# A change to a kernel

A Trainium2 kernel in Tile for eight cores. Each change is traced through the code before it is run; then its result is given, and at the end why.

## The inputs

From the reference program:

~~~python
D_MODEL = 1024
BATCH = 1
SEQ = 128
DEPTH = 2
DEC_BATCH = 1
DEC_SEQ = 256
PAST_LEN = 128
GRID_W = 64
N_HEADS = 8
N_KV_HEADS = 2
HEAD_DIM = 64
ATTN_W = N_HEADS * HEAD_DIM
KV_W = N_KV_HEADS * HEAD_DIM
POOL_WINDOWS = (2, 4, 8, 16)
POOL_GROUPS = len(POOL_WINDOWS)
POOL_GROUP_W = 128
POOL_W = POOL_GROUPS * POOL_GROUP_W
A_IN_W = ATTN_W + 2 * KV_W + POOL_W
MIX_W = ATTN_W + POOL_W
CONV_W = D_MODEL
CONV_K = 3
PEER_HEADS = 8
PEER_NKEYS = 128
PEER_EXPERTS = PEER_NKEYS * PEER_NKEYS
PEER_TOPK = 16
PEER_DK = 128
PEER_BLOCK = 128
Q_BLOCK = 128
ROPE_THETA = 10000.0
N_ATTN_LAYERS = (DEPTH + 1) // 2
N_CONV_LAYERS = DEPTH // 2
EPS = 1e-6
kernel_name = "hybrid_diffusion_attn_pool_conv_peer_step"
_drawn_inputs = setup_float32
def setup_float32(seed: int = 0) -> dict:
    key = jax.random.key(0)
    ks = jax.random.split(key, 24)
    def nrm(k, shape, s):
        return jax.random.normal(k, shape, jnp.float32) * s
    D = D_MODEL
    return {
        "x_prompt": nrm(ks[0], (BATCH, SEQ, D), 1.0),
        "x_sample": nrm(ks[1], (DEC_BATCH, DEC_SEQ, D), 1.0),
        "cache_k": nrm(ks[2], (DEC_BATCH, N_ATTN_LAYERS, PAST_LEN, N_KV_HEADS, HEAD_DIM), 1.0),
        "cache_v": nrm(ks[3], (DEC_BATCH, N_ATTN_LAYERS, PAST_LEN, N_KV_HEADS, HEAD_DIM), 1.0),
        "c": nrm(ks[4], (DEC_BATCH, D), 1.0),
        "c_ctx": nrm(ks[5], (D,), 1.0),
        "mod_w": nrm(ks[6], (DEPTH, D, 6 * D), 0.5 * D ** -0.5),
        "mod_b": nrm(ks[7], (DEPTH, 6 * D), 0.02),
        "norm1_g": 1.0 + nrm(ks[8], (DEPTH, D), 0.02),
        "norm2_g": 1.0 + nrm(ks[9], (DEPTH, D), 0.02),
        "a_in_w": nrm(ks[10], (N_ATTN_LAYERS, D, A_IN_W), D ** -0.5),
        "a_out_w": nrm(ks[11], (N_ATTN_LAYERS, MIX_W, D), MIX_W ** -0.5),
        "q_norm_g": 1.0 + nrm(ks[12], (N_ATTN_LAYERS, HEAD_DIM), 0.02),
        "k_norm_g": 1.0 + nrm(ks[13], (N_ATTN_LAYERS, HEAD_DIM), 0.02),
        "pool_w": nrm(ks[14], (N_ATTN_LAYERS, POOL_GROUPS, POOL_GROUP_W, POOL_GROUP_W), POOL_GROUP_W ** -0.5),
        "pool_scale": 0.5 + nrm(ks[15], (N_ATTN_LAYERS, POOL_W), 0.1),
        "c_in_w": nrm(ks[16], (N_CONV_LAYERS, D, 3 * CONV_W), D ** -0.5),
        "c_conv_w": nrm(ks[17], (N_CONV_LAYERS, CONV_K, CONV_W), CONV_K ** -0.5),
        "c_out_w": nrm(ks[18], (N_CONV_LAYERS, CONV_W, D), CONV_W ** -0.5),
        "peer_wq": nrm(ks[19], (DEPTH, D, PEER_HEADS * 2 * PEER_DK), D ** -0.5),
        "peer_subkeys": nrm(ks[20], (DEPTH, 2, PEER_NKEYS, PEER_DK), PEER_DK ** -0.5),
        "peer_u": nrm(ks[21], (DEPTH, PEER_EXPERTS, D), D ** -0.5),
        "peer_v": nrm(ks[22], (DEPTH, PEER_EXPERTS, D), 0.5),
        "final_g": 1.0 + nrm(ks[23], (D,), 0.02),
    }
def setup_float32(seed=0):
    import zlib
    import numpy as np
    out = dict(_drawn_inputs(seed))
    spreads = {}
    factors = {'cache_k': 3.857,
     'cache_v': 3.38,
     'norm1_g': 2.959,
     'norm2_g': 3.024,
     'q_norm_g': 8.0,
     'k_norm_g': 2.819,
     'final_g': 2.918}
    for name, (base, spread) in spreads.items():
        noise = np.random.default_rng([zlib.crc32(name.encode()), seed]).standard_normal(out[name].shape)
        drawn = base * np.exp(spread * noise) if base else spread * noise
        out[name] = __import__('jax').numpy.asarray(drawn.astype(out[name].dtype))
    for name, factor in factors.items():
        out[name] = (out[name] * factor).astype(out[name].dtype)
    return out
def setup_inputs():
    return {k: jnp.asarray(v).astype(jnp.bfloat16) for k, v in setup_float32(0).items()}
~~~

## The kernel

This version passes the check below. Parts that the changes do not touch are left out, as marked.

~~~python
import numpy as np
from concourse import mybir, bass
from concourse.kernels.custom_comms.mesh import tile_mesh_einops_device
BF = mybir.dt.bfloat16
F32 = mybir.dt.float32
F16 = mybir.dt.float16
I32 = mybir.dt.int32
OP = mybir.AluOpType
AF = mybir.ActivationFunctionType
AX = mybir.AxisListType
SH = ("core_a", "core_b", "hbm")
GROUPS = [list(range(8))]
EPS = 1e-6
# ... lines 14 to 55 left out
    for g, win in enumerate((2, 4, 8, 16)):
# ... lines 57 to 64 left out
def _body(tc, ins, outs):
    nc = tc.nc
    V, S, P, T = nc.vector, nc.scalar, nc.gpsimd, nc.tensor
# ... lines 68 to 70 left out
    NT = (16, 32)
    NA = (128, 256)
    A, B = 0, 1
# ... lines 74 to 83 left out
    with tc.sbuf_pool(name="sb", bufs=1) as sb, \
# ... lines 85 to 87 left out
        def pt(shape, dt, tag, name):
            return ps.tile(shape, dt, tag=tag, name=name, bufs=banks[tag])
        crow = sb.tile([16, 128], BF, name="crow")
        nc.sync.dma_start(out=crow[0:8, :], in_=ins["c_ctx"].rearrange("(k p) -> k p", p=128))
        S.dma_start(out=crow[8:16, :], in_=ins["c"][0].rearrange("(k p) -> k p", p=128))
# ... lines 93 to 102 left out
        m0 = m0p.__enter__()
# ... lines 104 to 109 left out
        def uvt(name):
            return sb.tile([128, 2048], BF, name=name, tag="uv", bufs=16)
# ... lines 112 to 122 left out
        one_a = sb.tile([128, 1], F32, name="one_a")
        V.memset(one_a[:], 0.0)
        warm = sb.tile([128, 1], F32, name="warm")
        S.activation(warm[:], one_a[:], AF.Exp)
        ident = sb.tile([128, 128], BF, name="ident")
        V.memset(ident[:], 0.0)
        P.affine_select(ident[:], ident[:], pattern=[[-1, 128]], compare_op=OP.not_equal, fill=1.0, base=0,
                        channel_multiplier=1)
        identh = sb.tile([128, 128], F16, name="identh")
        V.tensor_copy(identh[:], ident[:])
        ones = sb.tile([128, 128], BF, name="ones")
        V.memset(ones[:], 1.0)
        nrange = sb.tile([128, 1], F32, name="nrange")
        V.memset(nrange[:], -VAL_RANGE / 2)
        def preload(func):
            S.activation(warm[:], one_a[:], func)
        cp_ = pt([128, 16], BF, "tr", "cp_")
        T.transpose(cp_[:], crow[:], ident[0:16, 0:16])
        cvec = sb.tile([128, 16], F32, name="cvec")
        V.tensor_copy(cvec[:], cp_[:])
        sg = sb.tile([128, 16], F32, name="sg")
        S.activation(sg[:], cvec[:], AF.Exp, scale=-1.0)
        V.tensor_scalar(sg[:], sg[:], 1.0, None, OP.add)
        V.reciprocal(sg[:], sg[:])
        sc = sb.tile([128, 8, 2], F16, name="sc")
        V.tensor_tensor(sc[:].rearrange("p k s -> p s k"), cvec[:].rearrange("p (s k) -> p s k", s=2),
                        sg[:].rearrange("p (s k) -> p s k", s=2), OP.mult)
        vp = pt([128, 128], BF, "tr", "vp")
        T.transpose(vp[:], vrow[:], ident[:])
        vec = sb.tile([128, 128], F32, name="vec")
# ... lines 153 to 155 left out
        V.tensor_scalar(vec[:, rows["n1"]:rows["fg"] + 8], vec[:, rows["n1"]:rows["fg"] + 8], 32.0, None, OP.mult)
        def rsq(out, in_, n):
            w = in_.shape[-1]
            v = wk.tile([128, w], F32, name="rsv", tag=f"rsv{w}")
            V.tensor_scalar(v[:], in_, n * EPS, None, OP.add)
            S.activation(v[:], v[:], AF.Sqrt)
            V.reciprocal(out, v[:])
        mods, late = {}, {}
        def modulation(l, modw):
            mp = pt([128, 6, 2], F32, "sc", f"mp{l}")
            for m in range(6):
                for k in range(8):
                    T.matmul(mp[:, m, :], lhsT=modw[m // 2][:, k, (m % 2) * 128:(m % 2) * 128 + 128], rhs=sc[:, k, :],
                             start=(k == 0), stop=(k == 7))
            mine = sb.tile([128, 6, 2], F32, name=f"mine{l}")
            late["mine"] = V.tensor_tensor(mine[:], mp[:],
                            vcol("mod_b", 6 * l, 6 * l + 6).unsqueeze(2).to_broadcast([128, 6, 2]), OP.add)
            ma = sb.tile([128, 8, 12], F32, name=f"ma{l}")
            exch(ma[:], mine[:].rearrange("p m s -> p (m s)"), repeat="R p f -> S p R f")
            return ma
        def modulation_b(l, ma):
            mv = ma[:].rearrange("p r (m s) -> p (r m) s", s=2).rearrange("p (t k) s -> p t k s", k=8)
            sca = sb.tile([128, 2, 8, 2], F32, name=f"sca{l}")
            for n, key in ((0, "n1"), (1, "n2")):
                i = V.scalar_tensor_tensor(sca[:, n], mv[:, 3 * n + 1], 1.0,
                                       vcol(key, 8 * l, 8 * l + 8).unsqueeze(2).to_broadcast([128, 8, 2]),
                                       OP.add, OP.mult)
            mods[l] = (mv, sca)
            return i
        def mvec(l, t, s):
            mv, sca = mods[l]
            src = sca[:, t // 3] if t % 3 == 1 else mv[:, t]
            return src[:, :, s:s + 1].to_broadcast([128, 8, NT[s]])
        preload(AF.Sqrt)
        ss = m0.tile([128, 3], F32, name="ss")
# ... lines 191 to 204 stand in the diff
        rope = m0.tile([128, 2, 2, 64], F32, name="rope")
        nc.sync.dma_start(out=rope[:], in_=rope_c[:])
        ckv = m0.tile([128, 2, 64], BF, name="ckv")
        nc.sync.dma_start(out=ckv[:, 0, :], in_=ins["cache_k"][0, 0, :, 0, :])
        nc.sync.dma_start(out=ckv[:, 1, :], in_=ins["cache_v"][0, 0, :, 0, :])
        band = m0.tile([128, 640], F16, name="band")
        nc.sync.dma_start(out=band[:], in_=band_c[bass.ds(pid // 2, 1)].rearrange("a p f -> (a p) f"))
        poolw = m0.tile([128, 64], BF, name="poolw")
        nc.sync.dma_start(out=poolw[:], in_=ins["pool_w"][0, 0])
        pscb = m0.tile([128, 1], BF, name="pscb")
        nc.sync.dma_start(out=pscb[64:128, :], in_=ins["pool_scale"].rearrange("a p -> p a"))
        xo = m0.tile([48, 1024], BF, name="xo")
        nc.sync.dma_start(out=xo[0:16, :], in_=ins["x_prompt"][0, bass.ds(pid * 16, 16), :])
        nc.sync.dma_start(out=xo[16:48, :], in_=ins["x_sample"][0, bass.ds(pid * 32, 32), :])
        for t in (1, 2, 0):
            junk = m0.tile([128, 1024], BF, name="junk", tag="junk", bufs=2)
# ... lines 221 to 226 stand in the diff
                hp = pt([128, 2, 384], F16, ("tr", "tr", "sc", "g")[k // 2], f"hp{k}")
            hps.append(hp[:, k % 2, :])
        for t in (1, 2, 0):
            for k in range(8):
                T.transpose(hps[k][:, t * 128:t * 128 + 128], xs[:, t, k * 128:k * 128 + 128], identh[:])
        ramp = sb.tile([128, 128, 16], F16, name="ramp")
        P.iota(ramp[:], pattern=[[1, 128], [0, 16]], base=0, channel_multiplier=0,
# ... lines 234 to 240 stand in the diff
        V.tensor_scalar(gain[:, 1, :], gp[:, 64:128], 8.0, None, OP.mult)
        psc = m0.tile([128, 1], F32, name="psc")
        V.tensor_copy(psc[64:128, :], pscb[64:128, :])
        vh = m0.tile([128, 4, 64], F16, name="vh")
        ckh = m0.tile([128, 64], F16, name="ckh")
        V.tensor_copy(ckh[:], ckv[:, 0, :])
        V.tensor_copy(vh[:, 3, :], ckv[:, 1, :])
        gc = m0.tile([128, 2, 2, 64], F32, name="gc")
        gs = m0.tile([128, 2, 2, 64], F32, name="gs")
        for t in range(2):
            P.tensor_tensor(gc[:, t], gain[:], rope[:, t, 0:1, :].to_broadcast([128, 2, 64]), OP.mult)
            for a in range(2):
                g4 = gain[:, a].rearrange("p (s h f) -> p s h f", s=2, h=2)
                o4 = gs[:, t, a].rearrange("p (s h f) -> p s h f", s=2, h=2)
# ... lines 255 to 272 stand in the diff
                un = sb.tile([128, 2, 1024], BF, name=f"un{l}_{c}", tag="un", bufs=3)
                d = nc.sync.dma_start(out=un[:], in_=ins["peer_u"][l, c * 256:c * 256 + 256].rearrange(
                    "(j p) d -> p j d", p=128))
                if on is not None:
                    gate(d, on)
                uns.append(un)
            def unit(c, j, eng):
                if j == 0:
                    uts.append(uvt(f"ut{l}_{c}")[:].rearrange("p (j k e) -> p j k e", j=2, k=8))
                un, ut = uns[c], uts[c]
                up = pt([128, 8, 128], BF, "tr", "up")
                for k in range(8):
                    T.transpose(up[:, k, :], un[:, j, k * 128:k * 128 + 128], ident[:])
                if eng == "V":
                    V.tensor_copy(ut[:, j], up[:])
                else:
                    S.copy(ut[:, j], up[:])
# ... lines 290 to 293 left out
        def scorew_load(l, on):
# ... lines 295 to 297 left out
            sk = sb.tile([128, 2, 128], BF, name=f"sk{l}", tag="sk")
            nc.sync.dma_start(out=sk[:], in_=ins["peer_subkeys"][l].rearrange("a e d -> e a d"))
            return wq, sk
        def scorew_units(l, wq, sk, eng):
            skT = sb.tile([128, 2, 128], BF, name=f"skT{l}", tag="skT")
            wqT = uvt(f"wqT{l}")[:].rearrange("p (a k e) -> p a k e", a=2, k=8)
            ws = sb.tile([128, 8, 256], F16, name=f"ws{l}", tag="ws")
            def copy(o, i):
                if eng == "V":
                    V.tensor_copy(o, i)
                else:
                    S.copy(o, i)
            def skt():
                skp = pt([128, 2, 128], BF, "tr", "skp")
                for a in range(2):
                    T.transpose(skp[:, a, :], sk[:, a, :], ident[:])
                copy(skT[:], skp[:])
            def wqt(a):
                wp = pt([128, 8, 128], BF, "tr", "wp")
                for k in range(8):
                    T.transpose(wp[:, k, :], wq[:, k, a * 128:a * 128 + 128], ident[:])
                copy(wqT[:, a], wp[:])
            def wsu(k):
                wsp = pt([128, 2, 2, 128], F32, "tr", "wsp")
# ... lines 322 to 324 left out
                copy(ws[:, k:k + 2, :], wsp[:].rearrange("p j a e -> p j (a e)"))
# ... lines 326 to 331 left out
        wq0, sk0 = scorew_load(0, mod0_done)
        sw0, ws0 = scorew_units(0, wq0, sk0, "S")
        wo0 = sb.tile([128, 8, 1024], BF, name="wo0", tag="wo")
        for h in range(2):
            gate(nc.sync.dma_start(out=wo0[64 * h:64 * h + 64],
                                   in_=ins["a_out_w"][0, 512 * h:512 * h + 512].rearrange("(r p) d -> p r d", p=64)),
                 mod0_done)
        uu0, uts0, uload = u_units(0, "S", mod0_done)
        for c in range(3):
            uload(c)
        last = {"i": mod0_done}
# ... lines 343 to 347 left out
            modw1.append(mw)
        for c in range(3):
            load_modw1(c)
        vts0, vts1 = [], []
        for c in range(2):
            load_v(0, c, vts0, mod0_done)
        for_u0 = iter(uu0)
        def fill(it, n=1):
            for _ in range(n):
# ... lines 357 to 384 stand in the diff
        o6 = t2[:].rearrange("p t a (s h f) -> p (t a s) h f", s=2, h=2)
# ... lines 386 to 437 stand in the diff
            S.activation(pr[:, t, 0:n], sps[t][:, 0:n], AF.Exp, bias=mx[:, t:t + 1], accum_out=zs[:, t:t + 1])
        def soft2(t):
# ... lines 440 to 485 stand in the diff
        x = {}
        off = (0, 16)
        def xtile(s, name):
            return sb.tile([128, 8, NT[s]], F32, name=f"x{name}{s}", tag=f"x{s}", bufs=2)
        for s in (B, A):
            x[s] = xtile(s, "0")
            V.tensor_copy(x[s][:], xp_[:, :, off[s]:off[s] + NT[s]])
        def ftile(s, name, dt=F32):
            return wk.tile([128, 8, NT[s]], dt, name=name, tag=f"{name}{s}", bufs=1)
        def gated_add(s, l, t, src, name):
            o = ftile(s, "go")
            V.tensor_tensor(o[:], src, mvec(l, t, s), OP.mult)
            xn = xtile(s, name)
            V.tensor_tensor(xn[:], x[s][:], o[:], OP.add)
            x[s] = xn
        def outproj(s, wo, l):
            yp = pt([128, 8, NT[s]], F32, "sc", f"oy{s}")
            for d in range(8):
                for r in range(8):
                    T.matmul(yp[:, d, :], lhsT=wo[:, r, d * 128:d * 128 + 128], rhs=mixr[s][:, r, :], start=(r == 0),
                             stop=(r == 7))
            gated_add(s, l, 2, yp[:], f"m{l}")
        def norm_a(s, gain_):
            xa = ftile(s, "xa")
            q = ftile(s, "nq", BF)
# ... lines 511 to 523 stand in the diff
            else:
                V.tensor_tensor(xa[:], xa[:], rb, OP.mult)
                V.tensor_tensor(out, xa[:], shift, OP.add)
# ... lines 527 to 535 stand in the diff
        def score_mm(s, ws):
            rt[s] = []
            for t in range(NA[s] // 128):
                sp = pt([128, 256], F32, "sc", "rsp")
                for k in range(8):
                    T.matmul(sp[:], lhsT=hall[s][:, k].rearrange("p r t -> p (r t)")[:, t * 128:t * 128 + 128],
                             rhs=ws[:, k, :], start=(k == 0), stop=(k == 7))
                rt[s].append(sp)
        def topk(s):
            nt = NA[s] // 128
            K16 = wk.tile([128, nt, 16], F32, name="K16", tag=f"K16{s}", bufs=1)
            for t in range(nt):
                sp = rt[s][t]
                se = wk.tile([128, 2, 128], F32, name="se", tag="se")
                V.scalar_tensor_tensor(se[:].rearrange("p a e -> p (a e)").bitcast(I32), sp[:].bitcast(I32), -128,
                                       iota[:], OP.bitwise_and, OP.bitwise_or)
                sv = wk.tile([128, 2, 16], F32, name="sv", tag="sv")
                se2 = wk.tile([128, 2, 128], F32, name="se2", tag="se2")
# ... lines 554 to 559 left out
                ix = wk.tile([128, 2, 16], I32, name="ix", tag="ix")
                V.tensor_scalar(ix[:, 0, :], sv[:, 0, :].bitcast(I32), 127, 7, OP.bitwise_and,
                                OP.logical_shift_left)
                V.tensor_scalar(ix[:, 1, :], sv[:, 1, :].bitcast(I32), 127, None, OP.bitwise_and)
                cd = wk.tile([128, 70], F32, name="cd", tag="cd")
                pay = wk.tile([128, 70], I32, name="pay", tag="pay")
                for src, dst, op in ((sv, cd, OP.add), (ix, pay, OP.bitwise_or)):
# ... lines 567 to 570 left out
                ct = wk.tile([128, 70], F32, name="ct", tag="ct")
                V.tensor_scalar(ct[:], cd[:], cd[:, 0:1], -VAL_RANGE, OP.subtract, OP.max)
                ki = wk.tile([128, 70], I32, name="ki", tag="ki")
                V.tensor_scalar(ki[:], ct[:], VAL_RANGE, VAL_ONE * 2 ** VAL_BITS, OP.add, OP.mult)
                kf = wk.tile([128, 70], F32, name="kf", tag="kf")
                V.scalar_tensor_tensor(kf[:].bitcast(I32), ki[:], -(2 ** VAL_BITS), pay[:], OP.bitwise_and,
                                       OP.bitwise_or)
                kf2 = wk.tile([128, 70], F32, name="kf2", tag="kf2")
# ... lines 579 to 582 left out
        def decode(s):
            nt = NA[s] // 128
            K16 = rt[s]
            ki16 = K16[:].bitcast(I32)
            dec = wk.tile([128, 2, nt, 16], I32, name="dec", tag=f"dec{s}", bufs=1)
            qv = wk.tile([128, nt, 16], I32, name="qv", tag=f"qv{s}", bufs=1)
            V.tensor_scalar(qv[:], ki16, VAL_BITS, None, OP.logical_shift_right)
            e = wk.tile([128, nt, 16], F32, name="e", tag=f"e{s}", bufs=1)
            th = wk.tile([128, nt, 16], F32, name="th", tag=f"th{s}", bufs=1)
            S.activation(th[:], qv[:], AF.Tanh, scale=0.5 / VAL_ONE, bias=nrange[:])
            V.tensor_scalar(dec[:, 0], ki16, 7, 127, OP.logical_shift_right, OP.bitwise_and)
            V.tensor_scalar(dec[:, 1], ki16, 127, None, OP.bitwise_and)
            tt = wk.tile([128, nt, 3, 16], F16, name="tt", tag=f"tt{s}", bufs=1)
            V.tensor_copy(tt[:, :, 0:2, :].rearrange("p t j k -> p j t k"), dec[:])
            V.tensor_scalar(e[:], th[:], -1.0, 1.0, OP.mult, OP.add)
            V.reciprocal(e[:], e[:])
            V.scalar_tensor_tensor(e[:], th[:], 1.0, e[:], OP.add, OP.mult)
            z = wk.tile([128, nt], F32, name="z", tag=f"z{s}", bufs=1)
            V.tensor_reduce(z[:], e[:], AX.X, OP.add)
            V.reciprocal(z[:], z[:])
            V.tensor_tensor(tt[:, :, 2, :], e[:], z[:].unsqueeze(2).to_broadcast([128, nt, 16]), OP.mult)
            rt[s] = tt
        hks = {}
        def hk_exch(s, l):
            nt = NA[s] // 128
            tp = pt([48, NA[s]], F16, "tr", "tp")
            for t in range(nt):
                T.transpose(tp[:, t * 128:t * 128 + 128], rt[s][:, t].rearrange("p j k -> p (j k)"), identh[:])
            ts = wk.tile([48, NA[s]], F16, name="ts", tag=f"ts{s}", bufs=1)
            V.tensor_copy(ts[:], tp[:])
            hks[s] = sb.tile([128, 3, NT[s]], F16, name=f"hk{l}{s}", tag=f"hk{s}")
            exch(hks[s][:], ts[:], s, rearrange="R (j k) (S t) -> S (R k) j t", sizes=dict(k=16))
        oab = {}
        def onehot(s, c):
            oa = pp.tile([128, 128, 16], F16, name="oa", tag="oa", bufs=2)
            ob = pp.tile([128, 128, 16], F16, name="ob", tag="ob", bufs=2)
            def bc(j):
                return hks[s][:, j, c * 16:c * 16 + 16].unsqueeze(1).to_broadcast([128, 128, 16])
            V.tensor_tensor(ob[:], ramp[:], bc(1), OP.is_equal)
            V.tensor_tensor(oa[:], ramp[:], bc(0), OP.is_equal)
            V.tensor_tensor(oa[:], oa[:], bc(2), OP.mult)
            oab[s, c] = (oa, ob)
        gsds = {}
        def gate_mm(s, c, n4):
            if n4 == 0:
                gsds[s, c] = pp.tile([128, 8, 16, 16], F16, name=f"gsd{s}{c}", tag="gsd", bufs=2)
            gv = gsds[s, c][:].rearrange("p s j n -> p n (s j)")
            oa, ob = oab[s, c]
            gp = pt([128, 4, 128], F32, "g", "gp")
            for n in range(4):
                T.matmul(gp[:, n, :], lhsT=ob[:, :, n4 * 4 + n], rhs=oa[:, :, n4 * 4 + n], start=True, stop=True)
            S.copy(gv[:, n4 * 4:n4 * 4 + 4, :], gp[:])
        grs = {}
        def gate_ex(s, c):
            gr = pp.tile([128, 8, 16, 16], F16, name=f"gr{s}{c}", tag="gr", bufs=3)
# ... lines 638 to 641 left out
        def u_step(s, uts):
            acts[s] = pp.tile([128, 16, 8, NT[s]], F16, name=f"act{s}", tag=f"act{s}")
            def step(j):
                up = pt([128, NA[s]], F32, "mm", "upp")
# ... lines 646 to 648 left out
                last["i"] = S.activation(acts[s][:, j].rearrange("p r t -> p (r t)"), up[:], AF.Gelu)
            return step
        def wmul(s, c):
            sl = slice(c * 16, c * 16 + 16)
            for j in range(0, 16, 8):
                a = acts[s][:, j:j + 8, :, sl].rearrange("p j r n -> p r j n")
                V.tensor_tensor(a, a, grs[s, c][:, :, j:j + 8, :], OP.mult)
        yrs = {}
        CD = (4, 2)
        def v_step(s, vts, l):
# ... lines 659 to 661 left out
            def step(d):
                c, i = d // cd, d % cd
                if i == 0:
                    cur["ys"] = sb.tile([128, 8, cd, NT[s]], F16, name=f"ys{s}", tag=f"ys{s}", bufs=2)
                ys = cur["ys"]
                vp = pt([128, NA[s]], F32, "mm", "vpp")
# ... lines 668 to 670 left out
                last["i"] = S.copy(ys[:, :, i, :], vp[:].rearrange("p (s t) -> p s t", s=8))
                if i == cd - 1:
                    yr = sb.tile([128, 8, cd, NT[s]], F16, name=f"yr{s}", tag=f"yr{s}", bufs=8 // cd)
# ... lines 674 to 676 left out
            return step
        def ysum_mm(s, cs):
            if cs[0] == 0:
                yrs[s, "p"] = pt([128, 8, NT[s]], F32, "sc", f"ysum{s}")
            ysum = yrs[s, "p"]
            cd = CD[s]
            for c in cs:
                for r in range(8):
                    T.matmul(ysum[:, cd * c:cd * c + cd, :], lhsT=identh[:], rhs=yrs[s][c][:, r], start=(r == 0),
                             stop=(r == 7))
# ... lines 687 to 700 stand in the diff
        modulation_b(1, ma1)
        nc.sync.dma_start(out=outs[2][0, 0], in_=ko[:])
        nc.sync.dma_start(out=outs[3][0, 0], in_=vo[:])
        m0p.__exit__(None, None, None)
        ppp = tc.sbuf_pool(name="pp", bufs=1, reuse_waits="tile")
        pp = ppp.__enter__()
        cin = sb.tile([128, 8, 3, 128], BF, name="cin")
        wo1 = sb.tile([128, 8, 1024], BF, name="wo1", tag="wo")
        def load_cin(j):
            gate(nc.sync.dma_start(out=cin[:, :, j, :], in_=ins["c_in_w"][0].rearrange("(k p) c -> p k c", p=128)[
                :, :, bass.ds(pid * 128 + j * 1024, 128)]), last["i"])
        def load_wo1(q):
            gate(nc.sync.dma_start(out=wo1[:, 2 * q:2 * q + 2, :], in_=ins["c_out_w"][0].rearrange(
                "(r p) d -> p r d", p=128)[:, 2 * q:2 * q + 2, :]), last["i"])
        def gq(s, c, a, b):
            def f():
                for n4 in range(a, b):
                    gate_mm(s, c, n4)
                if b == 4:
                    gate_ex(s, c)
            return f
        def join(*ds):
            r = {}
            for d in ds:
                for i, f in d.items():
                    r.setdefault(i, []).extend(f)
            return r
        def peer_u(l, uts, ws, vts, units, extra):
            score_mm(B, ws)
            topk(B)
            run(16, u_step(B, uts), join({
                6: [lambda: decode(B)],
                7: [lambda: hk_exch(B, l), lambda: onehot(B, 0), lambda: onehot(B, 1)],
                10: [lambda: score_mm(A, ws), lambda: topk(A)],
                13: [gq(B, 0, 0, 1)], 14: [gq(B, 0, 1, 2)], 15: [gq(B, 0, 2, 4)],
            }, {j: [lambda: fill(units)] for j in range(16)},
# ... lines 737 to 744 stand in the diff
        def load_wq1():
            late["wq"] = scorew_load(1, last["i"])
        uu1, uts1, uload = u_units(1, "S")
        peer_u(0, uts0, ws0, vts0, for_u0, ({12: [lambda: load_cin(0)], 14: [lambda: load_cin(1)]}, {
            0: [lambda: load_cin(2)], 4: [load_wq1],
            8: [lambda: uload(0)], 10: [lambda: uload(1)], 12: [lambda: uload(2)],
        }))
        for_u1 = iter(uu1)
        sw1, ws1 = scorew_units(1, *late["wq"], "V")
        run(8, v_step(B, vts0, 0), join(a_gates(), {
        }, {d: [lambda d=d: load_wo1(d)] for d in range(0, 4)},
            {d: [lambda: fill(for_u1), sw1[d - 2]] for d in range(2, 8)}))
        run(8, v_step(A, vts0, 0), {
            0: [lambda: ysum_mm(B, (0, 1, 2)), sw1[6]],
            1: [lambda: ysum_mm(B, (3,)), lambda: ysum_x(B, 0), lambda: nq.update({B: norm_a_l(B, 1, 0)})],
            3: [lambda: norm_gather(B, 1, 0, *nq[B])],
        })
        cps = {}
        def conv_mm(s):
            cps[s] = []
            for j in (1, 2, 0):
                cp = pt([128, NA[s]], F32, "mm", f"cp{j}")
# ... lines 767 to 770 left out
        def conv_rest(s):
            n = NA[s]
            gcs = pp.tile([128, n], F32, name="gcs", tag=f"gcs{s}")
            S.copy(gcs[:], cps[s][0][:])
            ups = pp.tile([128, n + 2], F32, name="ups", tag=f"ups{s}")
            V.memset(ups[:], 0.0)
            V.tensor_tensor(ups[:, 1:n + 1], gcs[:], cps[s][1][:], OP.mult)
            cy = pp.tile([128, n], F32, name="cy", tag=f"cy{s}")
            V.tensor_scalar(cy[:], ups[:, 0:n], vcol("cw", 0, 1), None, OP.mult)
            V.scalar_tensor_tensor(cy[:], ups[:, 1:n + 1], vcol("cw", 1, 2), cy[:], OP.mult, OP.add)
            V.scalar_tensor_tensor(cy[:], ups[:, 2:n + 2], vcol("cw", 2, 3), cy[:], OP.mult, OP.add)
            mixc = sb.tile([128, 8, NT[s]], F16, name=f"mixc{s}", tag=f"mixs{s}")
            V.tensor_tensor(mixc[:], cps[s][2][:].rearrange("p (r t) -> p r t", r=8),
                            cy[:].rearrange("p (r t) -> p r t", r=8), OP.mult)
            mix_exch(s, mixc)
        conv_mm(B)
        conv_rest(B)
        ysum_mm(A, (0, 1))
        ysum_x(A, 0)
        nq[A] = norm_a_l(A, 1, 0)
        fill(for_u1, 1)
        norm_gather(A, 1, 0, *nq[A])
        fill(for_u1, 2)
        outproj(B, wo1, 1)
        nq[B] = norm_a_l(B, 1, 1)
# ... lines 796 to 808 stand in the diff
            nq[s] = norm_a(s, vcol("fg", 0, 8).unsqueeze(2).to_broadcast([128, 8, NT[s]]))
        def final_b(s):
            fn = ftile(s, "fn", BF)
            norm_b(s, *nq[s], fn[:], None)
            n = NT[s]
            fp = pt([n, 1024], BF, "tr", "fp")
            for k in range(8):
                T.transpose(fp[:, k * 128:k * 128 + 128], fn[:, k, :], ident[:])
            fs = sb.tile([n, 1024], BF, name=f"fs{s}")
            V.tensor_copy(fs[:], fp[:])
            fa = sb.tile([n, 8, 1024], BF, name=f"fa{s}", tag="wo")
            exch(fa[:], fs[:], s, repeat="R p f -> S p R f")
            nc.sync.dma_start(out=outs[s][0].rearrange("(r t) d -> t r d", r=8), in_=fa[:])
        run(8, v_step(A, vts1, 1), {
            0: [lambda: ysum_mm(B, (0, 1, 2))],
            1: [lambda: ysum_mm(B, (3,)), lambda: ysum_x(B, 1), lambda: final_a(B)],
            3: [lambda: final_b(B)],
        })
        ysum_mm(A, (0, 1))
        ysum_x(A, 1)
        final_a(A)
        final_b(A)
        ppp.__exit__(None, None, None)
~~~

## The check

Each version is built for the chip and then run in the instruction-level simulator with its race detector on. The run must end, and the outputs must be finite and agree with the reference within bounds. A version can fail by a data race, a semaphore race, a deadlock, NaN or inf, wrong values, a read of memory that it has not written, or a refusal by the build. The simulator fills memory that was never written with NaN and refuses most reads of bytes that still belong to an earlier tile. Tile gives a tile its slot at its first write; tiles of one tag take their slots in the order in which the code first writes them, while other ready work may be reordered; a deadlock over slots is found when the kernel is built. The race detector takes semaphore waits and drains, with what follows from them, as order. Queue order serves between TensorE's matmuls and transposes, except in the row-tile case below; on another engine it does not order a compute instruction's write after an earlier compute instruction's read, whatever the distance. It also counts as data races, when nothing orders them, two engines on one PSUM bank and 32-partition quadrant, reads included; two matmuls from different row tiles of one tiling mode into one bank and quadrant; and two Pool instructions in which different Q7 cores both read or both write the same 16 partitions, the cores being counted from each operand's start partition. A wait on an engine's compute instruction covers its earlier compute instructions. Most reads of SBUF or PSUM bytes last written under another tensor's name are refused, padding included.

## Change 1, to the kernel above

~~~diff
--- before.py
+++ after.py
@@ -191,14 +191,16 @@
         rst = m0.tile([128, 3], F32, name="rst")
         xs = m0.tile([128, 3, 1024], F16, name="xs")
         ma0 = modulation(0, modw0)
-        win = m0.tile([128, 8, 448], BF, name="win")
+        win = m0.tile([128, 8, 320], BF, name="win")
+        wino = m0.tile([128, 8, 128], BF, name="wino")
         aw = ins["a_in_w"][0].rearrange("(k p) c -> p k c", p=128)
         kv = pid // 4
         for o, cols in ((0, bass.ds(pid * 64, 64)), (64, bass.ds(kv * 64 + 512, 64)),
-                        (128, bass.ds(kv * 64 + 640, 64)), (320, bass.ds(576 - kv * 64, 64)),
-                        (384, bass.ds(704 - kv * 64, 64))):
+                        (128, bass.ds(kv * 64 + 640, 64))):
             gate(nc.sync.dma_start(out=win[:, :, o:o + 64], in_=aw[:, :, cols]), late["mine"])
         nc.sync.dma_start(out=win[:, :, 192:320], in_=aw[:, :, bass.ds(pid // 2 * 128 + 768, 128)])
+        for o, cols in ((0, bass.ds(576 - kv * 64, 64)), (64, bass.ds(704 - kv * 64, 64))):
+            nc.sync.dma_start(out=wino[:, :, o:o + 64], in_=aw[:, :, cols])
         grow = m0.tile([1, 128], BF, name="grow")
         S.dma_start(out=grow[:, 0:64], in_=ins["q_norm_g"][:, :])
         S.dma_start(out=grow[:, 64:128], in_=ins["k_norm_g"][:, :])
@@ -221,6 +223,8 @@
             S.activation(junk[:], xt[:, t, :], AF.Square, accum_out=ss[:, t:t + 1])
             rsq(rst[:, t:t + 1], ss[:, t:t + 1], 1024)
             V.tensor_scalar(xs[:, t, :], xt[:, t, :], rst[:, t:t + 1], None, OP.mult)
+            if t == 1:
+                late["m0"] = modulation_b(0, ma0)
         hps = []
         for k in range(8):
             if k % 2 == 0:
@@ -234,7 +238,24 @@
                allow_small_or_imprecise_dtypes=True)
         iota = sb.tile([128, 256], I32, name="iota")
         P.iota(iota[:], pattern=[[0, 2], [1, 128]], base=0, channel_multiplier=0)
-        gp = pt([128, 128], F32, "mm", "gp")
+        hT = sb.tile([128, 8, 384], F16, name="hT", tag="hall1", bufs=1)
+        mod0_done = late["m0"]
+        mv0, sca0 = mods[0]
+        zps = {t: pt([128, 320], F32, "mm", f"zp{t}") for t in (1, 2, 0)}
+        def hmod(eng, k, a, b, s):
+            if eng == "S":
+                S.activation(hT[:, k, a:b], hps[k][:, a:b], AF.Identity, scale=sca0[:, 0, k, s:s + 1],
+                             bias=mv0[:, 0, k, s:s + 1])
+            else:
+                V.tensor_scalar(hT[:, k, a:b], hps[k][:, a:b], sca0[:, 0, k, s:s + 1], mv0[:, 0, k, s:s + 1], OP.mult,
+                                OP.add)
+        for ts in ((1, 2), (0,)):
+            for k in range(8):
+                hmod("SV"[k % 2], k, ts[0] * 128, ts[-1] * 128 + 128, int(ts[0] > 0))
+                for t in ts:
+                    T.matmul(zps[t][:], lhsT=hT[:, k, t * 128:t * 128 + 128], rhs=win[:, k, :],
+                             start=(k == 0), stop=(k == 7))
+        gp = pt([128, 128], F32, "sc", "gp")
         T.matmul(gp[:], lhsT=ones[0:1, :], rhs=grow[:], start=True, stop=True)
         gain = m0.tile([128, 2, 64], F32, name="gain")
         V.tensor_copy(gain[:, 0, :], gp[:, 0:64])
@@ -255,18 +276,6 @@
                 r4 = rope[:, t, 1].rearrange("p (s h f) -> p s h f", s=2, h=2)
                 for h in range(2):
                     P.tensor_tensor(o4[:, :, h], g4[:, :, 1 - h], r4[:, :, h], OP.mult)
-        hT = sb.tile([128, 8, 384], F16, name="hT", tag="hall1", bufs=1)
-        mod0_done = modulation_b(0, ma0)
-        mv0, sca0 = mods[0]
-        zps = {t: pt([128, 512], F32, "mm", f"zp{t}") for t in (1, 2, 0)}
-        zn = (448, 320, 320)
-        for k in range(8):
-            S.activation(hT[:, k, 128:384], hps[k][:, 128:384], AF.Identity, scale=sca0[:, 0, k, 1:2],
-                         bias=mv0[:, 0, k, 1:2])
-            V.tensor_scalar(hT[:, k, 0:128], hps[k][:, 0:128], sca0[:, 0, k, 0:1], mv0[:, 0, k, 0:1], OP.mult, OP.add)
-            for t in (1, 2, 0):
-                T.matmul(zps[t][:, 0:zn[t]], lhsT=hT[:, k, t * 128:t * 128 + 128], rhs=win[:, k, 0:zn[t]],
-                         start=(k == 0), stop=(k == 7))
         def u_units(l, engs, on=None):
             uts, uns = [], []
             def load(c):
@@ -357,28 +366,27 @@
                 f = next(it, None)
                 if f:
                     f()
-        sqs = m0.tile([128, 7, 64], F32, name="sqs")
-        s7 = m0.tile([128, 7], F32, name="s7")
-        r7 = m0.tile([128, 7], F32, name="r7")
+        sqs = m0.tile([128, 6, 64], F32, name="sqs")
+        s7 = m0.tile([128, 6], F32, name="s7")
+        r7 = m0.tile([128, 6], F32, name="r7")
         qk = m0.tile([128, 3, 2, 64], F32, name="qk")
         qh = m0.tile([128, 3, 2, 64], F16, name="qh")
-        ok = m0.tile([128, 64], F32, name="ok")
-        vo = m0.tile([128, 2, 64], BF, name="vo")
-        ko = m0.tile([128, 2, 64], BF, name="ko")
         ph = m0.tile([128, 3, 128], F16, name="ph")
         t1 = m0.tile([128, 2, 2, 64], F32, name="t1")
         t2 = m0.tile([128, 2, 2, 64], F32, name="t2")
-        for t in (1, 2):
+        for t in (1, 2, 0):
             S.activation(sqs[:, 2 * t:2 * t + 2].rearrange("p a d -> p (a d)"), zps[t][:, 0:128], AF.Square)
-        V.tensor_reduce(s7[:, 2:6], sqs[:, 2:6], AX.X, OP.add)
-        rsq(r7[:, 2:6], s7[:, 2:6], 64)
+        V.tensor_reduce(s7[:], sqs[:], AX.X, OP.add)
+        rsq(r7[:], s7[:], 64)
         def qn(t):
             V.tensor_tensor(qk[:, t], zps[t][:, 0:128].rearrange("p (a d) -> p a d", a=2),
                             r7[:, 2 * t:2 * t + 2].unsqueeze(2).to_broadcast([128, 2, 64]), OP.mult)
         qn(1)
         qn(2)
-        S.activation(sqs[:, 0:2].rearrange("p a d -> p (a d)"), zps[0][:, 0:128], AF.Square)
-        S.activation(sqs[:, 6, :], zps[0][:, 320:384], AF.Square)
+        preload(AF.Exp)
+        for t in (1, 2, 0):
+            S.copy(ph[:, t, :], zps[t][:, 192:320])
+            S.copy(vh[:, t, :], zps[t][:, 128:192])
         V.tensor_tensor(t1[:], qk[:, 1:3], gc[:], OP.mult)
         q6 = qk[:, 1:3].rearrange("p t a (s h f) -> p (t a s) h f", s=2, h=2)
         g6 = gs[:].rearrange("p t a (s h f) -> p (t a s) h f", s=2, h=2)
@@ -386,52 +394,27 @@
         for h in range(2):
             V.tensor_tensor(o6[:, :, h], q6[:, :, 1 - h], g6[:, :, h], OP.mult)
         V.tensor_tensor(qh[:, 1:3], t1[:], t2[:], OP.add)
+        qT = m0.tile([64, 384], F16, name="qT")
+        kT = m0.tile([64, 512], F16, name="kT")
+        qkb = pt([64, 640], F16, "sc", "qkb")
+        T.transpose(qkb[:, 512:640], ckh[:], identh[:])
         for t in (1, 2):
-            S.copy(vh[:, t, :], zps[t][:, 128:192])
-            S.copy(ph[:, t, :], zps[t][:, 192:320])
-        V.tensor_reduce(s7[:, 0:2], sqs[:, 0:2], AX.X, OP.add)
-        V.tensor_reduce(s7[:, 6:7], sqs[:, 6:7], AX.X, OP.add)
-        for a in (0, 6):
-            rsq(r7[:, a:a + (2 if a == 0 else 1)], s7[:, a:a + (2 if a == 0 else 1)], 64)
+            T.transpose(qkb[:, t * 128 - 128:t * 128], qh[:, t, 0, :], identh[:])
+            T.transpose(qkb[:, t * 128 + 128:t * 128 + 256], qh[:, t, 1, :], identh[:])
+        V.tensor_copy(qT[:, 128:384], qkb[:, 0:256])
+        S.copy(kT[:, 128:512], qkb[:, 256:640])
         qn(0)
         V.tensor_tensor(qh[:, 0], qk[:, 0], gain[:], OP.mult)
-        S.copy(vh[:, 0, :], zps[0][:, 128:192])
-        S.copy(ph[:, 0, :], zps[0][:, 192:320])
-        S.copy(ok[:], zps[0][:, 320:384])
-        S.copy(vo[:, 0, :], zps[0][:, 128:192])
-        S.copy(vo[:, 1, :], zps[0][:, 384:448])
-        for f in sw0[0:3]:
-            f()
-        preload(AF.Exp)
-        qT = m0.tile([64, 384], F16, name="qT")
-        kT = m0.tile([64, 512], F16, name="kT")
-        qp = pt([64, 384], F16, "sc", "qp")
-        kp = pt([64, 512], F16, "sc", "kp")
-        T.transpose(kp[:, 384:512], ckh[:], identh[:])
-        for t in (1, 2):
-            T.transpose(qp[:, t * 128:t * 128 + 128], qh[:, t, 0, :], identh[:])
-            T.transpose(kp[:, t * 128:t * 128 + 128], qh[:, t, 1, :], identh[:])
-        for t in (0,):
-            T.transpose(qp[:, t * 128:t * 128 + 128], qh[:, t, 0, :], identh[:])
-            T.transpose(kp[:, t * 128:t * 128 + 128], qh[:, t, 1, :], identh[:])
-        V.tensor_copy(qT[:], qp[:])
-        V.tensor_copy(kT[:], kp[:])
+        qka = pt([64, 256], F16, "sc", "qka")
         mx = m0.tile([128, 3], F32, name="mx")
         zs = m0.tile([128, 3], F32, name="zs")
         pr = m0.tile([128, 3, 384], F16, name="pr")
         pT = m0.tile([128, 896], F16, name="pT")
         sps = {}
-        for t in (1, 2, 0):
+        def scores(t):
             ks, n = (0, 128) if t == 0 else (128, 384)
             sps[t] = sp = pt([128, 512], F32, "mm", "sp")
             T.matmul(sp[:, 0:n], lhsT=qT[:, t * 128:t * 128 + 128], rhs=kT[:, ks:ks + n], start=True, stop=True)
-        dp = pt([128, 384], F32, "g", "dp")
-        T.matmul(dp[:, 0:128], lhsT=ph[:, 0, :], rhs=band[:, 0:128], start=True, stop=True)
-        for kt in range(2):
-            T.matmul(dp[:, 128:384], lhsT=ph[:, 1 + kt, :], rhs=band[:, 128 + kt * 256:384 + kt * 256],
-                     start=(kt == 0), stop=(kt == 1))
-        dT = m0.tile([128, 384], F16, name="dT")
-        S.copy(dT[:], dp[:])
         def soft(t):
             n = 128 if t == 0 else 384
             V.tensor_reduce(mx[:, t:t + 1], sps[t][:, 0:n], AX.X, OP.max, negate=True)
@@ -440,46 +423,57 @@
             n = 128 if t == 0 else 384
             V.reciprocal(zs[:, t:t + 1], zs[:, t:t + 1])
             V.tensor_scalar(pr[:, t, 0:n], pr[:, t, 0:n], zs[:, t:t + 1], None, OP.mult)
+        scores(1)
+        scores(2)
+        for a in range(2):
+            T.transpose(qka[:, a * 128:a * 128 + 128], qh[:, 0, a, :], identh[:])
         soft(1)
         soft(2)
+        V.tensor_copy(qT[:, 0:128], qka[:, 0:128])
+        V.tensor_copy(kT[:, 0:128], qka[:, 128:256])
+        scores(0)
         soft2(1)
         soft(0)
         soft2(2)
-        soft2(0)
+        dp = pt([128, 384], F32, "g", "dp")
+        T.matmul(dp[:, 0:128], lhsT=ph[:, 0, :], rhs=band[:, 0:128], start=True, stop=True)
+        for kt in range(2):
+            T.matmul(dp[:, 128:384], lhsT=ph[:, 1 + kt, :], rhs=band[:, 128 + kt * 256:384 + kt * 256],
+                     start=(kt == 0), stop=(kt == 1))
+        dT = m0.tile([128, 384], F16, name="dT")
+        S.copy(dT[:], dp[:])
+        ptb = pt([128, 3, 256], F16, "sc", "ptb")
+        for t in (1, 2):
+            for kt in range(3):
+                T.transpose(ptb[:, kt, (t - 1) * 128:t * 128], pr[:, t, kt * 128:kt * 128 + 128], identh[:])
+        V.tensor_copy(pT[:, 128:512], ptb[:].rearrange("p a b -> p (a b)")[:, 0:384])
+        S.copy(pT[:, 512:896], ptb[:].rearrange("p a b -> p (a b)")[:, 384:768])
         yp = pt([128, 384], F32, "g", "yp")
         T.matmul(yp[64:128, :], lhsT=poolw[:], rhs=dT[:], start=True, stop=True)
         mixs = {s: sb.tile([128, 8, NT[s]], F16, name=f"mixs{s}", tag=f"mixs{s}") for s in (B, A)}
         S.activation(mixs[B][64:128], yp[64:128, 128:384].rearrange("p (s t) -> p s t", s=8), AF.Copy,
                      scale=psc[64:128, :])
-        S.activation(mixs[A][64:128], yp[64:128, 0:128].rearrange("p (s t) -> p s t", s=8), AF.Copy,
-                     scale=psc[64:128, :])
-        preload(AF.Sqrt)
-        for f in sw0[3:]:
-            f()
-        ptb = pt([128, 3, 256], F16, "sc", "ptb")
-        for t in (1, 2):
-            for kt in range(3):
-                T.transpose(ptb[:, kt, (t - 1) * 128:t * 128], pr[:, t, kt * 128:kt * 128 + 128], identh[:])
-        pta = pt([128, 128], F16, "sc", "pta")
-        T.transpose(pta[:], pr[:, 0, 0:128], identh[:])
-        V.tensor_copy(pT[:, 128:896], ptb[:].rearrange("p a b -> p (a b)"))
-        V.tensor_copy(pT[:, 0:128], pta[:])
+        soft2(0)
         opb = pt([128, 256], F32, "mm", "opb")
         for kt in range(3):
             T.matmul(opb[0:64, :], lhsT=vh[:, 1 + kt, :], rhs=pT[:, 128 + kt * 256:384 + kt * 256],
                      start=(kt == 0), stop=(kt == 2))
-        opa = pt([128, 128], F32, "mm", "opa")
-        T.matmul(opa[0:64, :], lhsT=vh[:, 0, :], rhs=pT[:, 0:128], start=True, stop=True)
         V.tensor_copy(mixs[B][0:64], opb[0:64, :].rearrange("p (s t) -> p s t", s=8))
-        V.tensor_copy(mixs[A][0:64], opa[0:64, :].rearrange("p (s t) -> p s t", s=8))
         mixr = {}
         def mix_exch(s, m):
             mixr[s] = sb.tile([128, 8, NT[s]], F16, name=f"mixr{s}", tag=f"mixr{s}")
             exch(mixr[s][:], m[:], s, rearrange="R p S f -> S p R f")
         mix_exch(B, mixs[B])
+        preload(AF.Sqrt)
+        pta = pt([128, 128], F16, "sc", "pta")
+        T.transpose(pta[:], pr[:, 0, 0:128], identh[:])
+        V.tensor_copy(pT[:, 0:128], pta[:])
+        opa = pt([128, 128], F32, "mm", "opa")
+        T.matmul(opa[0:64, :], lhsT=vh[:, 0, :], rhs=pT[:, 0:128], start=True, stop=True)
+        S.activation(mixs[A][64:128], yp[64:128, 0:128].rearrange("p (s t) -> p s t", s=8), AF.Copy,
+                     scale=psc[64:128, :])
+        V.tensor_copy(mixs[A][0:64], opa[0:64, :].rearrange("p (s t) -> p s t", s=8))
         mix_exch(A, mixs[A])
-        P.tensor_tensor(ko[:, 0, :], qk[:, 0, 1, :], gain[:, 1, :], OP.mult)
-        V.scalar_tensor_tensor(ko[:, 1, :], ok[:], r7[:, 6:7], gain[:, 1, :], OP.mult, OP.mult)
         xp_ = pt([128, 8, 48], BF, "sc", "xp_")
         for k in range(8):
             T.transpose(xp_[:, k, :], xo[:, k * 128:k * 128 + 128], ident[0:48, 0:48])
@@ -511,13 +505,27 @@
             V.tensor_tensor(q[:], x[s][:], x[s][:], OP.mult)
             P.tensor_tensor(xa[:], x[s][:], gain_, OP.mult)
             return xa, q
-        def norm_b(s, xa, q, out, shift):
+        def rsq_newton(out, in_, n, w):
+            v = wk.tile([128, w], F32, name="rnv", tag=f"rnv{w}", bufs=1)
+            y = wk.tile([128, w], F32, name="rny", tag=f"rny{w}", bufs=1)
+            a = wk.tile([128, w], F32, name="rna", tag=f"rna{w}", bufs=1)
+            V.tensor_scalar(v[:], in_, n * EPS, None, OP.add)
+            V.tensor_scalar(y[:].bitcast(I32), v[:].bitcast(I32), 1, None, OP.logical_shift_right)
+            V.tensor_scalar(y[:].bitcast(I32), y[:].bitcast(I32), -1.0, float(0x5f3759df), OP.mult, OP.add)
+            for i in range(3):
+                V.scalar_tensor_tensor(a[:], y[:], -0.5, y[:], OP.mult, OP.mult)
+                V.tensor_tensor(a[:], a[:], v[:], OP.mult)
+                V.scalar_tensor_tensor(out if i == 2 else y[:], a[:], 1.5, y[:], OP.add, OP.mult)
+        def norm_b(s, xa, q, out, shift, newton=False):
             n = NT[s]
             np_ = pt([128, n], F32, "sc", "np_")
             for k in range(8):
                 T.matmul(np_[:], lhsT=ones[:], rhs=q[:, k, :], start=(k == 0), stop=(k == 7))
             r = wk.tile([128, n], F32, name="nr", tag=f"nr{s}")
-            rsq(r[:], np_[:], 1024)
+            if newton:
+                rsq_newton(r[:], np_[:], 1024, n)
+            else:
+                rsq(r[:], np_[:], 1024)
             rb = r[:].unsqueeze(1).to_broadcast([128, 8, n])
             if shift is None:
                 V.tensor_tensor(out, xa[:], rb, OP.mult)
@@ -527,9 +535,9 @@
         hall = {}
         def norm_a_l(s, l, n):
             return norm_a(s, mvec(l, 3 * n + 1, s))
-        def norm_gather(s, l, n, xa, q):
+        def norm_gather(s, l, n, xa, q, newton=False):
             hs = ftile(s, "hs", F16)
-            norm_b(s, xa, q, hs[:], mvec(l, 3 * n, s))
+            norm_b(s, xa, q, hs[:], mvec(l, 3 * n, s), newton)
             hall[s] = sb.tile([128, 8, 8, NT[s]], F16, name=f"hall{l}{n}{s}", tag=f"hall{s}", bufs=1)
             exch(hall[s][:], hs[:], s, repeat="R p k t -> S p k R t")
         rt = {}
@@ -687,14 +695,31 @@
         def ysum_x(s, l):
             gated_add(s, l, 5, yrs[s, "p"][:], f"v{l}")
         nq = {}
-        fill(for_u0, 2)
+        for f in sw0[0:3]:
+            f()
         outproj(B, wo0, 0)
         nq[B] = norm_a_l(B, 0, 1)
         outproj(A, wo0, 0)
         norm_gather(B, 0, 1, *nq[B])
         nq[A] = norm_a_l(A, 0, 1)
-        fill(for_u0, 2)
+        for f in sw0[3:]:
+            f()
         norm_gather(A, 0, 1, *nq[A])
+        ok = m0.tile([128, 64], F32, name="ok")
+        oks = m0.tile([128, 64], F32, name="oks")
+        so = m0.tile([128, 1], F32, name="so")
+        vo = m0.tile([128, 2, 64], BF, name="vo")
+        ko = m0.tile([128, 2, 64], BF, name="ko")
+        zpo = pt([128, 128], F32, "mm", "zpo")
+        for k in range(8):
+            T.matmul(zpo[:], lhsT=hT[:, k, 0:128], rhs=wino[:, k, :], start=(k == 0), stop=(k == 7))
+        S.copy(vo[:, 1, :], zpo[:, 64:128])
+        S.copy(vo[:, 0, :], vh[:, 0, :])
+        S.copy(ok[:], zpo[:, 0:64])
+        S.activation(oks[:], zpo[:, 0:64], AF.Square, accum_out=so[:])
+        P.tensor_tensor(ko[:, 0, :], qk[:, 0, 1, :], gain[:, 1, :], OP.mult)
+        rsq(so[:], so[:], 64)
+        V.scalar_tensor_tensor(ko[:, 1, :], ok[:], so[:], gain[:, 1, :], OP.mult, OP.mult)
         preload(AF.Gelu)
         fill(for_u0, 4)
         ma1 = modulation(1, modw1)
@@ -737,8 +762,9 @@
                 {2 * i: [lambda c=c: load_v(l, c, vts, last["i"])] for i, c in enumerate(range(len(vts) // 2, 8))}, extra[0]))
             run(16, u_step(A, uts), join({
                 0: [gq(B, 1, 0, 1)], 2: [gq(B, 1, 1, 2)], 4: [gq(B, 1, 2, 3)], 6: [gq(B, 1, 3, 4)],
-                7: [lambda: decode(A)],
-                8: [lambda: hk_exch(A, l), lambda: wmul(B, 0), lambda: wmul(B, 1), lambda: onehot(A, 0)],
+                1: [lambda: decode(A)],
+                5: [lambda: hk_exch(A, l), lambda: onehot(A, 0)],
+                7: [lambda: wmul(B, 0), lambda: wmul(B, 1)],
             }, extra[1]))
         def a_gates():
             return {0: [lambda: preload(AF.Sqrt), gq(A, 0, 0, 2)], 1: [gq(A, 0, 2, 4), lambda: wmul(A, 0)]}
@@ -796,13 +822,12 @@
         conv_mm(A)
         norm_gather(B, 1, 1, *nq[B])
         conv_rest(A)
+        preload(AF.Gelu)
         fill(for_u1, 3)
-        outproj(A, wo1, 1)
-        nq[A] = norm_a_l(A, 1, 1)
-        fill(for_u1, 2)
-        norm_gather(A, 1, 1, *nq[A])
-        preload(AF.Gelu)
-        peer_u(1, uts1, ws1, vts1, for_u1, ({}, {}))
+        peer_u(1, uts1, ws1, vts1, for_u1, ({
+            1: [lambda: outproj(A, wo1, 1), lambda: nq.update({A: norm_a_l(A, 1, 1)})],
+            3: [lambda: norm_gather(A, 1, 1, *nq[A], newton=True)],
+        }, {}))
         run(8, v_step(B, vts1, 1), a_gates())
         fss = {}
         def final_a(s):
~~~

### Trace

1. Hunks in order.
 - `win` shrinks to 320 columns; `wino` is new in `m0`.
 - `modulation_b(0, ma0)` moves into the `t == 1` trip.
 - `hT`, `zps` (now [128,320]) and `hmod` move ahead of the gain; `gp` goes from tag "mm" to "sc".
 - Statistics shrink from 7 to 6 columns; `ok/vo/ko` leave this place.
 - `qkb` and `qka` replace `qp` and `kp`; scores, softmax and pooling are reordered; `pta/opa` follow `mix_exch(B)`.
 - `rsq_newton` and a `newton` argument are new.
 - `sw0` moves beside `outproj`; the other head is computed as `zpo`.
 - `decode(A)`, `hk_exch(A)`, `onehot(A,0)`, `wmul` move within the second `u_step`.
 - The last `outproj(A)`/`norm_gather(A)` move into `peer_u(1)`.

2. Projection columns. `win` holds q 0:64, k 64:128, v 128:192, pool 192:320, and `zps` uses all 320. `wino` 0:64 comes from column `576 - kv * 64`, 64:128 from `704 - kv * 64`, the earlier 320:384 and 384:448. Both halves are written by DMA before `zpo` reads `wino[:, k, :]`. `vo[:, 1]` takes 64:128 and `ok` takes 0:64, so the roles match. `vo[:, 0]` now comes from F16 `vh`, one small extra rounding.

3. `hmod`. First trip: k=0, S, columns 128:384, s=1. Middle: k=5, V, same columns. Last: `ts=(0,)`, k=7, V, columns 0:128, s=0. All 384 columns of each k are written before their matmuls. Question: `hps[0]` (S) and `hps[1]` (V) lie in one `hp` tile, 2*384*2 = 1536 B, one bank; do the engines collide? They are parts of one tile, and Tile serializes two engines on one bank within a tensor. Pointer scalars `sca0` and `mv0` are both F32, so the shared dtype that the Trainium skill asks for under scalar operands holds. `mods[0]` is set in the t==1 trip, before `mv0, sca0 = mods[0]`.

4. Accumulation. The three `zps` groups are open together, but are separate "mm" tiles, hence separate banks; a `start` clears only its own bank's bits, the per-bank rule in the Trainium skill's PSUM page. `gp` in "sc" follows `mp0` and `hp4`; `hp4`'s last readers are the `hmod` calls before it, so its slot can come free.

5. Attention layout. `qkb` is 640*2 = 1280 B. q for t=1,2 sits at 0 and 128 and goes to `qT[:,128:384]`. k sits at 256, 384, cache at 512; copying 256:640 to `kT[:,128:512]` puts t=1 at 128, t=2 at 256, cache at 384, as `scores` wants. `qka` fills `qT` and `kT` 0:128 before `scores(0)`. `ptb` is 768 values; halves 0:384 and 384:768 go to `pT` 128:512 and 512:896. `pT[:,0:128]` comes from `pta` before `opa`. All bytes are written before reading.

6. "mm" slots. `scores(1)` needs `zps[1]` or another slot freed: the Square, `qn(1)` and both `S.copy` for t=1 precede it. `scores(0)` is third; `qn(0)` and the t=0 copies precede it. `zpo` comes after `opb/opa`, whose readers are earlier. No later reader holds these.

7. The tag of `hT`. It is "hall1", bufs=1, and `hall[B]` uses `f"hall{s}"` with B = 1: the same slot. Question: `norm_gather(B, 0, 1, ...)` first writes `hall[B]`, yet `zpo` reads `hT` later in the text; does this deadlock? The write of `hall[B]` must wait for `hT`'s release, which depends on the `zpo` matmuls. Those need `hT`, `wino` and an "mm" slot; none derives from `hall[B]`, from `norm_gather(A)` or from `sw0`. The `wino` DMA is issued long before. The matmuls are ready work and may be scheduled ahead of the blocked exchange. Hence these operands show no cycle. The body of `exch` is left out; the printed lines show no edge from it to `zpo`. Overwriting early is excluded by the same release.

8. Other-head norm. `accum_out=so[:]` is written by the Square, `rsq` uses `rsv1`, and `ko[:,1]` multiplies `ok`, `so` and gain. `ko[:,0]` reads `qk` and `gain`, still alive since `m0p.__exit__` comes later. `outs` DMAs follow.

9. `rsq_newton`. Shift on an I32 view, then `-1.0 * y + 0x5f3759df`. The vector ALU is fp32, exact only below 2^24, so the seed is off by some 64 to 128 integer units out of about 10^9: a relative error near 1e-5, harmless as a seed. Each loop: a = -0.5y²; a = a·v; y = (a+1.5)y, the right iteration; three bring it to fp32 level. Only `in_` is in PSUM, one tensor input. Every tile is written before being read, with 64-byte rows.

10. The second `u_step`. `decode(A)` at 1 follows `topk(A)` from B's trip 10. `onehot(A,0)` at 5 takes a third `oa/ob`: with bufs=2 it needs (B,0) released, last read by `gq(B,0,2,4)` at trip 15 of the B loop. (B,1) keeps the other until trip 6. `wmul(B,1)` at 7 follows `gate_ex(B,1)` at 6.

11. `peer_u(1)`. `score_mm(B)` holds two "sc" tiles; `topk(B)` reads them before `outproj(A)` at 1 in the text. `hall[A]` is made at 3, read by `score_mm(A)` at 10. `wo1` is read before `fa` takes tag "wo".

12. Unit counts. Layer 0 has 4 prefilled units and one per trip, so trip j=15 has all 16. Layer 1: 6+1+2+3 = 12 prefilled, the rest by trip 3. `ut6` and `ut7` now interleave with layer-1 `load_v`; layer-0 users of tag "uv" all precede, so slots free. `wqT0` is still first written before `ut0`.

13. Weighing. No fault is established. The riskiest new access is the `zpo` read of `hT` across the reuse of "hall1"; the operands of `T.matmul(zpo[:], lhsT=hT[:, k, 0:128], rhs=wino[:, k, :]` are independent of the blocked write. A pass is expected, with a slot deadlock as the main residual risk.

Verdict before the run: it passes the check (chance of passing: 76 in 100).

### Result

The version passed the check.

## Why change 1 passed

A near version deadlocked:

~~~text
concourse.bass_interp.DeadlockException: Deadlock detected!
Tile gp_352 (needed by I-353, InstMatmult from kernel.py::259) is waiting for a slot of tag 'mm' of pool 'ps' (bufs=3); all of that tag's slots are held by zp0_311, zp1_309, zp2_310.
Tile un0_3_819 (needed by I-820, InstDMACopy from kernel.py::283) is waiting for a slot of tag 'un' of pool 'sb' (bufs=3); all of that tag's slots are held by un0_0_385, un0_1_387, un0_2_389.
If the tiles on a line above must be live at the same time, raise bufs= for their tag or give some of them another tag.
[cut]
~~~

From that version to this one:

~~~diff
--- before.py
+++ after.py
@@ -256,5 +256,5 @@
                     T.matmul(zps[t][:], lhsT=hT[:, k, t * 128:t * 128 + 128], rhs=win[:, k, :],
                              start=(k == 0), stop=(k == 7))
-        gp = pt([128, 128], F32, "mm", "gp")
+        gp = pt([128, 128], F32, "sc", "gp")
         T.matmul(gp[:], lhsT=ones[0:1, :], rhs=grow[:], start=True, stop=True)
         gain = m0.tile([128, 2, 64], F32, name="gain")
~~~

The fragile place is the PSUM tag of `gp`. `zps = {t: pt([128, 320], F32, "mm", f"zp{t}") for t in (1, 2, 0)}` now has its matmuls ahead of the `gp` matmul, and the message gives "mm" `bufs=3`. The three `zp` tiles therefore hold every "mm" slot when `gp` is first written.

The message shows that they do not come free first. All their printed readers, the Square activations, `qn` and the copies into `ph` and `vh`, stand after the `gp` matmul in the code. Tiles of one tag take slots in code order. `gp` feeds `gain`, `gain` feeds `gc` and `gs`, and those feed `t1`/`t2` and `qh`, but none of the printed readers of the `zp` tiles takes any of these as an operand. The edge that closes the cycle is therefore not visible in the printed lines.

In the near version the message says exactly this: `gp_352` waits for 'mm', held by `zp0_311, zp1_309, zp2_310`. The second line, `un0_3_819` waiting for 'un', is likely a consequence further downstream.

The line `gp = pt([128, 128], F32, "sc", "gp")` takes `gp` out of that queue. Its "sc" predecessors in the printed lines, `mp0` and `hp4`, are last read by `mine` and by `hmod`, neither of which needs `gain`. The deciding rule, slots per tag given at first write, comes from the message and the check.

On a chip. No chip run of this version is shown, and a pass in the simulator leaves that open.

The trace in hindsight. Step 4 decided it, in part: it saw `gp` in "sc" behind `mp0` and `hp4` and closed it by `hp4`'s readers. It did not ask what the old tag would have done, which is the fault the near version shows. Step 6 counted "mm" slots from `scores(1)` on, and so passed over `gp`.

One clause of step 4 is false, though harmless: the loop over `((1, 2), (0,))` ends the groups of `zps[1]` and `zps[2]` before the first matmul into `zps[0]`, so two groups are open together, not three. The result settles, for the simulator, the doubt of step 7: the "hall1" reuse between `hT` and `hall[B]` built without a slot deadlock. Step 7 rested partly on the left-out body of `exch`, and step 12's slot count on `load_v`, also left out.

To carry over. When matmuls into several tiles of a PSUM tag are moved ahead of another tile of that tag, compare the tag's `bufs` with the tiles still unread, and check what frees the later tile's slot: readers that stand after it in the code are a risk, and a certain deadlock if every tile that holds a slot of the tag has a reader that needs its result.
